# A change to a kernel

A Trainium2 kernel in raw Bass. Each change is traced through the code before it is run; then its result is given, and at the end why.

## The inputs

From the reference program:

~~~python
D_MODEL = 1024
BATCH = 1
SEQ = 256
DEPTH = 2
GRID_W = 64
HEAD_DIM = 64
A_Q_HEADS = 8
A_KV_HEADS = 2
A_GROUP = A_Q_HEADS // A_KV_HEADS
B_HEADS = 4
B_V_DIM = 2 * HEAD_DIM
A_WIDTH = A_Q_HEADS * HEAD_DIM
B_WIDTH = B_HEADS * B_V_DIM
A_Q_COLS = A_Q_HEADS * HEAD_DIM
A_KV_COLS = A_KV_HEADS * HEAD_DIM
B_QK_COLS = 2 * B_HEADS * HEAD_DIM
B_V_COLS = B_HEADS * B_V_DIM
IN_COLS = A_Q_COLS + 2 * A_KV_COLS + 2 * B_QK_COLS + B_V_COLS
N_BRANCH = 2
D_FF = 2816
Q_BLOCK = 128
ROPE_THETA = 10000.0
ROPE_AXIS_DIM = HEAD_DIM // 2
N_ADA = 9
EPS = 1e-6
CTX_LEN = 256
MIX_HALF = D_MODEL // 2
RET_HEADS = 4
RET_DV = MIX_HALF // RET_HEADS
RET_DK = RET_DV // 2
RET_DECAY_BASE = 5
GLA_HEADS = 4
GLA_DV = MIX_HALF // GLA_HEADS
GLA_DK = GLA_DV // 2
GLA_GATE_RANK = 16
GLA_GATE_TAU = 16.0
SCAN_CHUNK = 64
RET_QK = RET_HEADS * RET_DK
RET_V = RET_HEADS * RET_DV
GLA_QK = GLA_HEADS * GLA_DK
GLA_V = GLA_HEADS * GLA_DV
ATT_HEAD_DIM = 64
ATT_Q_HEADS = D_MODEL // ATT_HEAD_DIM
def setup_inputs(seed=0):
    out = dict(first_inputs(seed))
    for name, value in second_inputs(seed + 1).items():
        if name != "x":
            out[name + "_2"] = value
    return out
def setup_inputs(seed=0):
    import zlib
    import numpy as np
    out = dict(_drawn_inputs(seed))
    spreads = {}
    factors = {'ada_b': 4.479,
     'norm_g': 7.278,
     'qk_g': 8.0,
     'lam_p': 8.0,
     'subln_g': 8.0,
     'b_gate': 24.742,
     'final_g': 2.777,
     'ev_gla_gk_b_2': 8.0,
     'ev_gla_norm_g_2': 91.068,
     'od_sink_2': 34.157,
     'ev_ret_theta_2': 6.468}
    for name, (base, spread) in spreads.items():
        noise = np.random.default_rng([zlib.crc32(name.encode()), seed]).standard_normal(out[name].shape)
        drawn = base * np.exp(spread * noise) if base else spread * noise
        out[name] = __import__('jax').numpy.asarray(drawn.astype(out[name].dtype))
    for name, factor in factors.items():
        out[name] = (out[name] * factor).astype(out[name].dtype)
    return out
~~~

## The kernel

This version passes the check below. Parts that the changes do not touch are left out, as marked.

~~~python
from contextlib import ExitStack
import numpy as np
import concourse.bass as bass
from concourse import mybir
F32 = mybir.dt.float32
F32R = mybir.dt.float32r
ALU = mybir.AluOpType
ACT = mybir.ActivationFunctionType
AX_X = mybir.AxisListType.X
P = 128
T = 256
D = 1024
# ... lines 13 to 71 left out
        self.sem, self.name, self.book, self.count = sem, name, book, 0
# ... lines 73 to 80 left out
    def at(self, key):
        if self.book["known"]:
            return self.book[self.name, key]
        return 1
def program(nc, A, out_ap, book):
    ctx = ExitStack()
    with ctx:
# ... lines 88 to 112 left out
        R = ctx.enter_context(nc.psum_tensor("R", [P, 4, 512], F32))
        Y = ctx.enter_context(nc.psum_tensor("Y", [P, 4, 512], F32))
# ... lines 115 to 122 left out
        def part(at, blocks, width=T):
# ... lines 124 to 175 left out
        MODS = {
            "start": ([ada(0, 0), ada(0, 1)], []),
            "F0": ([ada(0, 2)], [ada(0, v) for v in range(3, 8)]),
# ... lines 179 to 199 left out
        PHASES = [("F0", 33), ("in0", 9), ("gate0", 8), ("out0", 8), ("F1", 33),
# ... lines 201 to 209 left out
        for name in ("F0", "F1", "F2", "F3", "Mc", "M0", "M1"):
            pair0[name] = n
            n += 11 if name[0] == "F" else 16
        ff0 = {name: i for i, name in enumerate(("F0", "F1", "F2", "F3", "Mc", "M0", "M1"))}
# ... lines 214 to 216 left out
        mod_step = sem("mod_step")
# ... lines 218 to 225 left out
        lrw_landed = signal("lrw_landed")
        out_landed = sem("out_landed")
        pe_out = signal("pe_out")
        act_out = signal("act_out")
        dve_out = signal("dve_out")
        x_split = signal("x_split")
        drained = signal("drained")
        drained_v = signal("drained_v")
        act_chain, dve_chain, pe_chain = sem("act_chain"), sem("dve_chain"), sem("pe_chain")
        START = 1
        hidp = hid[:].rearrange("p s f t -> p (s f) t")
        words = lambda ap: ap.rearrange("p b t -> p (b t)")
        rstd = hid[:, 2, 1, :]
        EVEN = {
            "proj": part(0, 24), "vtok": part(24, 8),
            "lrw": words(part(32, 1)).rearrange("p (k n) -> p k n", k=8),
            "gkw": arena[0:16, 33 * 256:35 * 256].rearrange("p (a n) -> p a n", a=2),
            "gkb": arena[0:1, 35 * 256:37 * 256].rearrange("p (a n) -> p a n", a=2),
            "eb": words(part(32, 1)), "ei": words(part(33, 1)),
            "kt": [part(34 + i, 2, P) for i in range(2)],
            "la": words(part(37, 4)).rearrange("p (d t f) -> p d t f", d=2, t=2),
            "fin": words(part(41, 4)).rearrange("p (u e) -> p u e", u=8),
            "ke": [words(part(45 + i, 1)) for i in range(2)],
            "sm": [words(hidp[:, 2 * i:2 * i + 2, :]) for i in range(2)],
            "sq": words(hidp[:, 4:6, :]), "lr": hidp[0:16, 4:6, :],
            "sp": [words(part(4 + 2 * i, 2)).rearrange("p (c e) -> p c e", c=4) for i in range(2)],
            "qd": [words(part(16 + i, 1)) for i in range(2)],
            "ki": [words(part(18 + i, 1)) for i in range(2)],
        }
        ODD = {
            "q": part(0, 8), "k": part(8, 2, 512), "v": part(12, 2, 512), "kdup": part(16, 4, 512),
            "vtok": part(24, 4), "p": [part(28 + 4 * i, 2, 512) for i in range(2)],
            "pt": [part(36 + 4 * i, 4) for i in range(2)],
        }
        one_block = lambda at: part(at, 1)[:, 0, :]
        beside_even = (part(24, 8), one_block(45), one_block(46), Y[:, 2, 0:T], Y[:, 3, 0:T])
        beside_mlp = (part(0, 8), one_block(8), one_block(9), R[:, 1, 0:T], R[:, 1, T:2 * T])
        STATS = {"n6": beside_even, "lc0": beside_even, "lx0": beside_mlp, "lc1": beside_mlp,
                 "n0": (part(24, 8), rstd, hid[:, 2, 0, :], None, R[:, 0, 0:T]),
                 "lx2": (nraw[:], one_block(8), one_block(9), R[:, 1, 0:T], R[:, 0, 0:T]),
                 "lx1": (part(24, 8), one_block(32), one_block(33), Y[:, 2, 0:T], Y[:, 3, 0:T])}
        alone = (nraw[:], rstd, hid[:, 2, 0, :], R[:, 1, 0:T], R[:, 0, 0:T])
        stats_of = lambda key: STATS.get(key, alone)
        EVEN_ORDER = (0, 1, 2, 3, 4, 5, 6, 7, 10, 11, 8, 9)
        MLP_LN = {"Mc": ("lx0", resx), "M0": ("lc1", resc)}
        EVEN_LN = {"c": ("n6", resx), "x": ("lc0", resc)}
        block = ctx.enter_context(nc.Block())
        @block.sync
        def _(sp):
            sp.wait_ge(dve_out.sem, dve_out.at("rows_clear0"))
            for g, o, k, c0, w, src in rows:
                sp.dma_start(arena[o:o + k, g * P + c0:g * P + c0 + w], src).then_inc(param_landed, 16)
            small = arena[0:1, 1024:1024 + 16 + 8 + 512]
            sp.dma_start(small[:, 0:16], A["od_sink_2"]).then_inc(param_landed, 16)
            sp.dma_start(small[:, 16:24], A["ev_ret_theta_2"].rearrange("a b c -> a (b c)")).then_inc(param_landed, 16)
            sp.dma_start(small[:, 24:536], A["lam_p"].rearrange("a b c -> (a b c)").rearrange("(a c) -> a c", a=1)).then_inc(param_landed, 16)
            def load(n, src, i=0, shape=(8, 256)):
                if n >= RING or not isinstance(i, int):
                    sp.wait_ge(lo_done, START + n - RING + 1 + 6 * i)
                dst = stage[:, n % RING, :].rearrange("p (a b) -> p a b", a=shape[0])
                sp.dma_start(dst, src).then_inc(chunk_landed[n % RING], 16)
            def cols(w, j, width=256):
                return w.rearrange("(k p) n -> p k n", p=P)[:, :, bass.ds(j * width, width)]
            def down_rows(w, j):
                return w.rearrange("(j f p) n -> j p f n", f=2, p=P)[bass.ds(j, 1), :, :, :] \
                        .rearrange("a p f n -> p (a f) n")
            def table_load(which, after):
                sp.wait_ge(*after)
                a = BASE_W + which * TABLE_W
                sp.dma_start(table[:], A["const"][:, a:a + TABLE_W]).then_inc(table_landed.sem, table_landed.dma(which))
            def ffn(name, l, i):
# ... lines 297 to 302 stand in the diff
                        load(n + 2 + 3 * j, cols(g, 2 * b + (1 + j)), b)
                        load(n + 3 + 3 * j, cols(u, 2 * b + (1 + j)), b)
                        load(n + 4 + 3 * j, down_rows(d, 2 * b + j), b, (2, 1024))
                load(n + 32, down_rows(d, 10), 0, (2, 1024))
            def mlp(name, l):
                n = first[name]
                w1, w2 = A["mlp_w1_2"][l], A["mlp_w2_2"][l]
                load(n, cols(w1, 0))
                with sp.Fori(0, BODIES) as b:
                    for j in range(3):
                        load(n + 1 + 2 * j, cols(w1, 3 * b + (1 + j)), b)
                        load(n + 2 + 2 * j, down_rows(w2, 3 * b + j), b, (2, 1024))
                load(n + 31, down_rows(w2, 15), 0, (2, 1024))
            def linear(name, w, k, at=0, first_chunk=0):
                for c in range(first_chunk, k):
                    load(first[name] + c, cols(w, at + c))
            def mixer(l):
                linear(f"in{l}", A["w_in"][l], 9)
                linear(f"gate{l}", A["w_gate"][l], 8)
                n = first[f"out{l}"]
                for c in range(2):
                    load(n + c, cols(A["w_ba"][l], c, 512), 0, (4, 512))
                for c in range(2):
                    load(n + 2 + c, cols(A["w_bb"][l], c, 512), 0, (4, 512))
                for c in range(4):
                    load(n + 4 + c, cols(A["w_o"][l], c))
            def even_small(which):
                sp.wait_ge(dve_out.sem, dve_out.at(("even_free", which)))
                e = EVEN
                key = lrw_landed
                sp.dma_start(e["lrw"], A["ev_w_in_2"][0].rearrange("(k p) n -> p k n", p=P)[:, :, 3072:3104]).then_inc(key.sem, key.dma((which, 0)))
                sp.dma_start(e["gkw"], A["ev_gla_gk_w_2"][0].rearrange("a r n -> r a n")).then_inc(key.sem, key.dma((which, 1)))
                sp.dma_start(e["gkb"], A["ev_gla_gk_b_2"].rearrange("a b n -> a (b n)")).then_inc(key.sem, key.dma((which, 2)))
            sp.wait_ge(mod_step, 6)
            ffn("F0", 0, 0)
            table_load(0, (param_landed, 16))
            mixer(0)
            ffn("F1", 0, 1)
            ffn("F2", 1, 0)
            mixer(1)
            ffn("F3", 1, 1)
            table_load(1, (dve_out.sem, dve_out.at("table_free")))
            ev = A["ev_w_in_2"][0]
            for c in range(12):
                if c == RING:
                    even_small("c")
                load(first["evc"] + c, cols(ev, EVEN_ORDER[c]))
            linear("evoc", A["ev_w_out_2"][0], 4)
            even_small("x")
            for c in range(12):
                load(first["evx"] + c, cols(ev, EVEN_ORDER[c]))
            linear("evox", A["ev_w_out_2"][0], 4)
            mlp("Mc", 0)
            mlp("M0", 0)
            linear("odc", A["od_w_qkv_2"][0], 2, 4)
            linear("odx", A["od_w_qkv_2"][0], 6)
            linear("odo", A["od_w_out_2"][0], 4)
            mlp("M1", 1)
            for a in range(2):
                sp.wait_ge(act_out.sem, act_out.at(("out", a)))
                sp.dma_start(out_ap[0, a * P:(a + 1) * P, :], words(part(4 * a, 4))).then_inc(out_landed, 16)
            sp.wait_ge(out_landed, 32)
        @block.gpsimd
        def _(pool):
            def mod_load(m, w, l, v, i=0):
                for q in range(4):
                    c = 4 * m + q
                    if c >= 2:
                        pool.wait_ge(mod_step, 2 * (c - 1) + 8 * i)
                    src = w[l].rearrange("(k p) n -> p k n", p=P)[:, 2 * q:2 * q + 2, bass.ds(v * 1024, 1024)]
                    pool.dma_start(modw[:, c % 2, :].rearrange("p (a b) -> p a b", a=2), src).then_inc(mod_landed[c % 2], 16)
# ... lines 374 to 382 left out
        def _(pe):
# ... lines 384 to 409 left out
            def keep_warm(bank, count):
                for _ in range(count):
                    mm(bank, zero.to_broadcast([P, P]), zero.to_broadcast([P, 512]), start=True, stop=True)
# ... lines 413 to 419 left out
            def down_chunk(n, slot, i, opens, ends=None):
                pe.wait_ge(lo_done, START + n + 1 + 6 * i)
                for d in range(8):
# ... lines 423 to 428 left out
                    if ends in MODS and d == 5:
                        turn_mod(ends, mod_first[ends] + len(MODS[ends][0]) + len(MODS[ends][1]) - 1)
                last.then_inc(chunk_used, 1)
            def ffn(name):
# ... lines 433 to 449 left out
                with pe.Fori(0, BODIES) as b:
                    for j in range(2):
                        up_gate(1 + j, n + 2 + 3 * j, b)
                        up(1 + j, n + 3 + 3 * j, b)
                        if j == 0:
                            turn_mod(name, m, b)
# ... lines 456 to 461 left out
            def mlp(name):
# ... lines 463 to 468 left out
                    up_chunk(n, R[:, 0, :], i)
                def down(j, n, i=0):
                    pe.wait_ge(hidden_ready, START + pr + j + 1 + 3 * i)
                    down_chunk(n, j % 3, i, False, name if j == 15 else None)
                up(0, n)
                if name in MLP_LN:
                    mean_sums(*MLP_LN[name])
                zero_y()
                if name in MLP_LN:
                    column_sums(MLP_LN[name][0])
                m = mod_first[name] + len(MODS[name][0]) - 1 if name in MODS else None
                with pe.Fori(0, BODIES) as b:
                    for j in range(3):
                        up(1 + j, n + 1 + 2 * j, b)
                        if j == 0 and m is not None:
                            turn_mod(name, m, b)
                        down(j, n + 2 + 2 * j, b)
                down(15, n + 31)
            def turn_mod(phase, m, i=0, banks=None):
                banks = R[:, 2:4, :] if banks is None else banks
                pe.wait_ge(mod_step, 8 * (m + 1) + 8 * i)
                if m > 0:
                    pe.wait_ge(mod_taken, m + i)
                for k in range(KB):
                    last = nc.tensor.transpose(banks[:, k // 4, (k % 4) * P:(k % 4 + 1) * P], macc_of(phase, m)[:, k * P:(k + 1) * P], ident)
                last.then_inc(mod_turned, 1)
            def column_sums(key):
                src, _, _, _, out = stats_of(key)
                if key == "n6":
                    pe.wait_ge(dve_out.sem, dve_out.at((key, "res", 3)))
                if key in ("lx0", "lc1"):
                    pe.wait_ge(dve_out.sem, dve_out.at((key, "centered", 3)))
                for h in range(4):
                    pe.wait_ge(act_out.sem, act_out.at((key, "sq", h)))
                    for k in range(2 * h, 2 * h + 2):
                        last = mm(out, ones, src[:, k, :], start=k == 0, stop=k == 7, skip_group_check=True)
                last.then_inc(pe_out.sem, pe_out.next((key, "sum")))
            def mean_sums(key, src):
                if key in ("lc0", "lx1"):
                    pe.wait_ge(dve_out.sem, dve_out.at((key, "res", 3)))
                for k in range(8):
                    if k % 2 == 0:
                        pe.wait_ge(dve_out.sem, dve_out.at((key, "res", k // 2)))
                    last = mm(stats_of(key)[3], ones, src[:, k, :], start=k == 0, stop=k == 7, skip_group_check=True)
                last.then_inc(pe_out.sem, pe_out.next((key, "mean")))
            def rms_stat(key):
                column_sums(key)
                if key != "n0":
                    keep_warm(R[:, 1, :], 22)
            def ln_stat(key, res):
                mean_sums(key, res)
                column_sums(key)
                if key != "lx3":
                    keep_warm(R[:, 2, :], 36)
            def transpose(out, src, n=P):
                return nc.tensor.transpose(out, src, ident[0:n, 0:n])
            nparam = 16 * (len(rows) + 4)
            pe.wait_ge(param_landed, nparam)
            pe.wait_ge(dve_out.sem, dve_out.at("rows_clear0"))
            for g in range(groups):
                last = transpose(R[:, 0, g * P:(g + 1) * P], arena[:, g * P:(g + 1) * P])
            last.then_inc(pe_out.sem, pe_out.next("params"))
            for s, (src, res) in enumerate(((arena[:, 2048:4096], resx), (nraw[:].rearrange("p b t -> p (b t)"), resc))):
                v = src.rearrange("p (a d) -> p a d", a=2)
                pe.wait_ge(x_landed, 16 * (s + 1))
                for k in range(KB):
                    for a in range(2):
                        last = transpose(Y[:, k // 2, (k % 2) * T + a * P:(k % 2) * T + (a + 1) * P],
                                         v[:, a, k * P:(k + 1) * P])
                last.then_inc(pe_out.sem, pe_out.next(("turned", s)))
                if s == 0:
# ... lines 540 to 552 stand in the diff
                first_chunk(n, R[:, 0, :], ("in", l))
                qk_banks = ((0, 2, Y[:, 0, :]), (2, 2, Y[:, 1, :]), (4, 1, R[:, 3, 0:T]))
                for c in range(9):
                    if c >= 3:
                        pe.wait_ge(drained.sem, drained.at(("in", l, c - 3)))
                    if c:
                        up_chunk(n + c, R[:, c % 3, :])
                    if c == 3:
                        for g, (a, w, bank) in enumerate(qk_banks):
                            pe.wait_ge(act_out.sem, act_out.at(("hsq", l, g)))
                            mm(bank, K("blk"), words(part(18, 5)[:, a:a + w, :]), start=True, stop=True) \
                                .then_inc(pe_out.sem, pe_out.next(("hsum", l, g)))
                    if c == 4:
                        turn_mod(f"in{l}", mod_first[f"in{l}"], banks=Y[:, 2:4, :])
                    if c == 5:
                        for g, (a, w, bank) in enumerate(qk_banks):
                            pe.wait_ge(dve_out.sem, dve_out.at(("normed", l, g)))
                            mm(bank, K("rot"), words(proj[:, a:a + w, :]), start=True, stop=True) \
                                .then_inc(pe_out.sem, pe_out.next(("rot", l, g)))
                    if c == 7:
                        pe.wait_ge(dve_out.sem, dve_out.at(("roped", l, 2)))
                        for e, sel in enumerate(("sel_even", "sel_odd")):
                            last = mm(R[:, 3, e * T:(e + 1) * T], K(sel), proj[:, 4, :], start=True, stop=True)
                        last.then_inc(pe_out.sem, pe_out.next(("kdup", l)))
                pe.wait_ge(drained.sem, drained.at(("in", l, 8)))
                pe.wait_ge(act_out.sem, act_out.at(("kdup", l)))
                for t in range(2):
                    transpose(R[:, 3, t * P:(t + 1) * P], proj[:, 5, t * P:(t + 1) * P])
                last = None
                for t in range(2):
                    for h in range(4):
                        last = transpose(R[:, t, h * P:(h + 1) * P], proj[:, 14 + h, t * P:(t + 1) * P])
                last.then_inc(pe_out.sem, pe_out.next(("vtok", l)))
                kdup = part(34, 2)
                vtok_a = part(36, 2, P)
                vtok_d = part(37, 2, 512)
                turned = nraw[:].rearrange("p b t -> p (b t)")
                pt_a = turned[:, 0:1024].rearrange("p (h k q) -> p h k q", h=2, k=2)
                pt_d = turned[:, 1024:1536].rearrange("p (k q) -> p k q", k=2)
                prob = lambda s: (part(41, 2), hid[:, 0, :, :]) if s % 2 == 0 else (hid[:, 1, :, :], hid[:, 2, :, :])
                def scores(s):
                    hp, qt = s // 2, s % 2
                    if s >= 2:
                        pe.wait_ge(act_out.sem, act_out.at(("exp", l, s - 2)))
                    for h in range(2):
                        q = proj[64 * h:64 * h + 64, hp, qt * P:(qt + 1) * P]
                        kv = (2 * hp + h) // 4
                        last = mm(R[:, 2 + s % 2, h * T:(h + 1) * T], q, kdup[64 * h:64 * h + 64, kv, :], start=True, stop=True)
                        if h == 0:
                            fence(last)
                    last.then_inc(pe_out.sem, pe_out.next(("sa", l, s)))
                    for m in range(2):
                        f = m * 4 + hp
                        r = 64 * (f % 2)
                        last = mm(Y[:, s % 2, m * T:(m + 1) * T], proj[r:r + 64, 6 + f // 2, qt * P:(qt + 1) * P],
                                  proj[r:r + 64, 10 + f // 2, :], start=True, stop=True)
                    last.then_inc(pe_out.sem, pe_out.next(("sd", l, s)))
                def turn(s):
                    pa, pd = prob(s)
                    pe.wait_ge(dve_out.sem, dve_out.at(("prob", l, s)))
                    if s >= 1:
                        pe.wait_ge(drained.sem, drained.at(("pt", l, s - 1)))
                    for h in range(2):
                        for k in range(2):
                            last = transpose(Y[:, 2, (2 * h + k) * P:(2 * h + k + 1) * P], pa[:, h, k * P:(k + 1) * P])
                    for k in range(2):
                        last = transpose(Y[:, 3, k * P:(k + 1) * P], pd[:, 0, k * P:(k + 1) * P])
                    last.then_inc(pe_out.sem, pe_out.next(("pt", l, s)))
                def values(hp):
                    pe.wait_ge(drained.sem, drained.at(("pt", l, 2 * hp + 1)))
                    if hp >= 1:
# ... lines 624 to 635 left out
                for s in range(8):
                    scores(s)
                    if s == 0:
                        pe.wait_ge(act_out.sem, act_out.at(("vtok", l)))
# ... lines 640 to 644 left out
                    if s == 0:
                        turn_mod(f"in{l}", mod_first[f"in{l}"] + 1, banks=Y[:, 2:4, :])
# ... lines 647 to 653 left out
                for c in range(4):
# ... lines 655 to 669 left out
                    if c == 0:
                        pe.wait_ge(act_out.sem, act_out.at(("osq", l)))
# ... lines 672 to 678 left out
            def even(which):
                e = EVEN
                proj, vtok = e["proj"], e["vtok"]
                E = EVEN
# ... lines 683 to 689 left out
                for c in range(12):
# ... lines 691 to 705 left out
                    if which == "x" and c in (5, 10):
                        turn_mod("evx", mod_first["evx"] + c // 10, banks=Y[:, 2:4, :])
                    if c == 2:
                        pe.wait_ge(act_out.sem, act_out.at(("lr", which)))
# ... lines 710 to 719 left out
                pe.wait_ge(act_out.sem, act_out.at(("la", which)))
# ... lines 721 to 727 left out
                keep_warm(R[:, 0, :], 6)
                def head_out(u):
                    return Y[:, 2 + (u // 2) % 2, :]
                def decays(u):
                    kind, blk, d = u // 4, (u // 2) % 2, u % 2
                    if kind == 1:
                        pe.wait_ge(dve_out.sem, dve_out.at(("la", which)))
                        if u >= 5:
                            pe.wait_ge(act_out.sem, act_out.at(("ee", which, u - 1)))
# ... lines 737 to 759 left out
                def states(u):
                    kind, blk, b = u // 4, (u // 2) % 2, u % 2
                    pe.wait_ge(drained.sem, drained.at(("ke", which, u)))
                    if u == 0:
                        pe.wait_ge(act_out.sem, act_out.at(("vt", which)))
# ... lines 765 to 777 left out
                def outputs(u):
# ... lines 779 to 789 left out
                    for h in range(2):
                        if h == 1:
                            fence(last)
                        for c in range(4):
                            last = mm(o[:, h * T + 64 * c:h * T + 64 * (c + 1)],
                                      E["sp"][b][64 * h:64 * h + 64, c, :],
# ... lines 796 to 798 left out
                def norm_sums(p):
                    pe.wait_ge(act_out.sem, act_out.at(("osq", which, p)))
                    mm(Y[:, p % 2, :], ones, E["sq"], start=True, stop=True) \
                        .then_inc(pe_out.sem, pe_out.next(("osum", which, p)))
                for u in range(8):
# ... lines 804 to 806 left out
                    if u < 3:
                        keep_warm(R[:, 0, :], 3)
# ... lines 809 to 811 left out
                    if u < 3:
                        keep_warm(R[:, 0, :], 3)
# ... lines 814 to 816 left out
                keep_warm(R[:, 0, :], 6)
                n = first["evo" + which]
                pe.wait_ge(act_out.sem, act_out.at(("orstd", which, 2)))
                first_chunk(n, Y[:, 0, :], ("evo", which), lambda: (norm_sums(3), keep_warm(R[:, 0, :], 16)))
                for c in range(1, 4):
                    up_chunk(n + c, Y[:, c, :])
            def odd():
# ... lines 824 to 829 left out
                keep_warm(R[:, 3, :], 36)
# ... lines 831 to 854 left out
                pe.wait_ge(act_out.sem, act_out.at("odvt"))
# ... lines 856 to 858 left out
                pe.wait_ge(act_out.sem, act_out.at("odkdup"))
                def scores(h):
                    r = 64 * (h % 2)
                    if h >= 2:
                        pe.wait_ge(act_out.sem, act_out.at(("odexp", h - 2)))
# ... lines 864 to 900 left out
            ffn("F0")
# ... lines 902 to 919 left out
            for k in range(KB):
                if k % 2 == 0:
                    pe.wait_ge(act_out.sem, act_out.at(("final", "n", k // 2)))
# ... lines 923 to 926 left out
        def _(act):
# ... lines 928 to 933 left out
            def done(ins, key):
                ins.then_inc(act_out.sem, act_out.next(key))
            def conv(n, i=0):
                if isinstance(i, int) and n + 6 * i >= NCH:
                    return
                s = n % RING
                act.wait_ge(chunk_landed[s], 16 * (n // RING + 1) + 32 * i)
                if n >= RING:
                    act.wait_ge(chunk_used, n - RING + 1 + 6 * i)
                nc.scalar.copy(whi[:, s, :], stage[:, s, :]).then_inc(hi_done, 1)
# ... lines 944 to 994 left out
            def squares(key, src, ready):
                nc.scalar.preload_act_table_set(LN_EXP)
                for h in range(4):
                    if key == "n0":
                        act.wait_ge(act_out.sem, act_out.at(("turned", 0)))
# ... lines 1000 to 1037 left out
            for s, res in enumerate((resx, resc)):
                act.wait_ge(pe_out.sem, pe_out.at(("turned", s)))
                done(nc.scalar.copy(res[:].rearrange("p b t -> p (b t)").rearrange("p (b t) -> p b t", b=4), Y[:]), ("turned", s))
# ... lines 1041 to 1051 left out
            def mixer(l):
# ... lines 1053 to 1077 left out
                turned = nraw[:].rearrange("p b t -> p (b t)")
                pt_a = turned[:, 0:1024].rearrange("p (h k q) -> p (h k) q", h=2, k=2)
                pt_d = turned[:, 1024:1536].rearrange("p (k q) -> p k q", k=2)
# ... lines 1081 to 1141 left out
            def even(which):
                E = EVEN
# ... lines 1144 to 1275 left out
            rms("n0", "F0", 0, 0)
            ffn("F0")
# ... lines 1278 to 1312 left out
        def _(dve):
# ... lines 1314 to 1323 left out
            def conv(n, i=0):
                if isinstance(i, int) and n + 6 * i >= NCH:
                    return
                s = n % RING
                dve.wait_ge(hi_done, n + 1 + 6 * i)
                v.tensor_tensor(wlo[:, s, :], stage[:, s, :], whi[:, s, :].bitcast(F32), ALU.subtract).then_inc(lo_done, 1)
            def mod_step_op(phase, m, which, t, i=0):
# ... lines 1331 to 1336 left out
                if t == 0:
                    if m > 1:
                        dve.wait_ge(mod_turned, m + i)
                    v.tensor_scalar(acc, w, cc, None, ALU.mult).then_inc(mod_step, 1)
                else:
                    dve.wait_ge(mod_step, 8 * m + t + 8 * i)
                    v.scalar_tensor_tensor(out=acc, in0=w, scalar=cc, in1=acc, op0=ALU.mult, op1=ALU.add).then_inc(mod_step, 1)
            def mod_single(phase, q, lo, hi):
                for t in range(lo, hi):
                    mod_step_op(phase, mod_first[phase] + q, MODS[phase][0][q][3], t)
# ... lines 1347 to 1350 left out
            def take_mod(m, i=0, banks=None):
                banks = R[:, 2:4, :] if banks is None else banks
                dve.wait_ge(mod_turned, m + 1 + i)
                dst = mcol[:, 8 * m:8 * m + 8] if isinstance(i, int) else mcol[:, bass.ds(8 * i + 8 * m, 8)]
                v.tensor_reduce(dst, banks.rearrange("p a (k n) -> p (a k) n", k=4), AX_X, ALU.add).then_inc(mod_taken, 1)
# ... lines 1356 to 1378 left out
            def ffn(name):
# ... lines 1380 to 1382 left out
                mod_single(name, 0, 0, 4)
# ... lines 1384 to 1386 left out
                mod_single(name, 0, 4, 8)
                with dve.Fori(0, BODIES) as b:
                    for j in range(2):
# ... lines 1390 to 1395 left out
                        if j == 0:
                            take_mod(m, b)
# ... lines 1398 to 1405 left out
            def mlp(name):
# ... lines 1407 to 1412 left out
                if name in MODS:
                    mod_single(name, 0, 6, 8)
# ... lines 1415 to 1419 left out
                def body(b):
                    for j in range(3):
# ... lines 1422 to 1424 left out
                        if name in MODS and j == 0:
                            take_mod(mod_first[name], b)
# ... lines 1427 to 1446 left out
            def ff_residual(name, key, res, gain, chunks):
                for b in range(4):
# ... lines 1449 to 1453 left out
                    if b == 1 and name in MODS:
                        take_mod(mod_first[name] + BODIES)
                        mod_bias(name, BODIES)
            def out_residual(key, n, res, gain, next_split=None, mods=None):
                for b in range(4):
# ... lines 1459 to 1462 left out
                    elif mods is not None:
                        mod_single(mods, 0, 2 * b, 2 * b + 2)
# ... lines 1465 to 1473 left out
            def split_lo(key, src=None, at=0, blocks=KB, q=0):
                src = nraw if src is None else src
                for h in range(blocks // 2):
                    dve.wait_ge(act_out.sem, act_out.at((key, "xhi", q + h)))
# ... lines 1478 to 1485 left out
            def take_root(key, eps):
                dve.wait_ge(act_out.sem, act_out.at((key, "rstd")))
# ... lines 1488 to 1497 left out
                link(v.scalar_tensor_tensor(out=ec("scale"), in0=mc(("ada", l, 3 * i + 1), 0, 8), scalar=1.0,
                                            in1=pc("norm_g", 24 * l + 8 * i, 8), op0=ALU.add, op1=ALU.mult))
                take_root(key, 1e-6)
                normal_split(key, target, resx, lambda k: mc(("ada", l, 3 * i), k))
            def normal_split(key, target, res, shift):
                rs = stats_of(key)[1]
                def normal(q):
                    for k in (2 * q, 2 * q + 1):
                        last = v.scalar_tensor_tensor(out=nraw[:, k, :], in0=res[:, k, :], scalar=ec("scale", k, 1), in1=rs,
                                                      op0=ALU.mult, op1=ALU.mult)
                    done(last, (target, "n", q))
                def lo(q):
                    dve.wait_ge(act_out.sem, act_out.at((target, "xhi", q)))
                    for k in (2 * q, 2 * q + 1):
                        last = v.scalar_tensor_tensor(out=xlo[:, k, :], in0=nraw[:, k, :], scalar=shift(k),
                                                      in1=xhi[:, k, :].bitcast(F32), op0=ALU.add, op1=ALU.subtract)
                    last.then_inc(x_split.sem, x_split.next((target, q)))
                normal(0)
                for q in range(1, 4):
                    normal(q)
                    lo(q - 1)
                lo(3)
            def ln(key, res, layer, i):
                ln_center(key, res)
                ln_finish(key, res, layer, i)
            def ln_center(key, res):
                dve.wait_ge(pe_out.sem, pe_out.at((key, "mean")))
                own((key, "res", 3))
                for h in range(4):
                    x = res[:, 2 * h:2 * h + 2, :]
                    done(v.scalar_tensor_tensor(out=x, in0=wide(stats_of(key)[3], 2), scalar=-1.0 / D, in1=x,
                                                op0=ALU.mult, op1=ALU.add), (key, "centered", h))
            def ln_finish(key, res, layer, i):
                take_root(key, 1e-5)
                link(v.tensor_tensor(res[:], res[:], wide(stats_of(key)[1]), ALU.mult))
                g, b = 16 * layer + 8 * i, 16 * layer + 8 * i
                for k in range(KB):
                    last = v.tensor_scalar(res[:, k, :], res[:, k, :], pc("ln_g", g + k), pc("ln_b", b + k), ALU.mult, ALU.add)
                link(last)
            def ln_modulated(key, res, layer, i, target, which, mod_layer, vec):
                at = 16 * layer + 8 * i
                link(v.scalar_tensor_tensor(out=ec("scale"), in0=mc(("mod", mod_layer, vec + 1, which), 0, 8), scalar=1.0,
                                            in1=pc("ln_g", at, 8), op0=ALU.add, op1=ALU.mult))
                link(v.scalar_tensor_tensor(out=ec("shift"), in0=mc(("mod", mod_layer, vec + 1, which), 0, 8), scalar=1.0,
                                            in1=pc("ln_b", at, 8), op0=ALU.add, op1=ALU.mult))
                done(v.tensor_tensor(ec("shift"), ec("shift"), mc(("mod", mod_layer, vec, which), 0, 8), ALU.add), (target, "shift"))
                take_root(key, 1e-5)
                own((target, "shift"))
                normal_split(key, target, res, lambda k: ec("shift", k, 1))
            def normal_residual(key, res, layer, i):
                at = 16 * layer + 8 * i
                link(v.tensor_tensor(res[:], res[:], wide(stats_of(key)[1]), ALU.mult))
                for k in range(KB):
                    last = v.tensor_scalar(res[:, k, :], res[:, k, :], pc("ln_g", at + k), pc("ln_b", at + k), ALU.mult, ALU.add)
                link(last)
            def modulated(key, res, which, layer, vec, split=True):
                link(v.tensor_scalar(ec("scale"), mc(("mod", layer, vec + 1, which), 0, 8), 1.0, None, ALU.add))
                affine(key, res, lambda k: ec("scale", k, 1), lambda k: mc(("mod", layer, vec, which), k))
                if split:
                    split_lo(key)
                else:
                    own((key, "n", 3))
            for i, count in enumerate((lo_done, gated_done, hidden_ready, act_done)):
                v.memset(stat[:, 72 + i:73 + i], 0.0).then_inc(count, START)
            done(v.memset(arena[:, (groups - 1) * P:groups * P], 0.0), "rows_clear0")
            dve.wait_ge(act_out.sem, act_out.at("cact"))
            mod_single("start", 0, 0, 8)
            dve.wait_ge(pe_out.sem, pe_out.at("params"))
            done(v.tensor_copy(pcol[:], R[:, 0, :]), "pcol")
            small = arena[0:1, 1024:1024 + 536]
            lam = small[:, 24:536].rearrange("p (x a n) -> p x a n", x=4, a=2)
# ... lines 1569 to 1574 stand in the diff
            dve.wait_ge(act_out.sem, act_out.at("lamexp"))
            e = stat[0:1, 0:4].rearrange("p (l a) -> p l a", a=2)
            link(v.tensor_tensor(stat[0:1, 4:6], e[:, :, 1], e[:, :, 0], ALU.subtract))
            for l in range(2):
                lam_init = 0.8 - 0.6 * float(np.exp(-0.3 * l))
# ... lines 1580 to 1585 stand in the diff
            lg = ec("lg_all").rearrange("p (a h) -> p a h", h=2)
            v.tensor_copy(ec("lg")[0:64, :], lg[0:64, :, 0])
# ... lines 1588 to 1597 stand in the diff
                ff_residual(name, key, resx, lambda k: ec("g2x", k, 1), 33)
            def mixer(l):
                n = first[f"in{l}"]
                proj = part(0, 18)
                dve.wait_ge(table_landed.sem, table_landed.at(0))
                cos, sin = cos_sin[:, 0, :], cos_sin[:, 1, :]
                m = mod_first[f"in{l}"]
                qk_banks = ((0, 2, Y[:, 0, :]), (2, 2, Y[:, 1, :]), (4, 1, R[:, 3, 0:T]))
                def rotate(g):
                    a, w, bank = qk_banks[g]
                    own(("normed", l, g))
                    rope(("roped", l, g), ("rot", l, g), proj[:, a:a + w, :], bank, part(28 + a, w), w, cos, sin)
                steps = (2, 2, 2, 2, 1, 2, 1, 1, 3)
                t = 0
                for c in range(9):
                    conv(n + c + 2)
                    if c == 4:
                        take_mod(m, banks=Y[:, 2:4, :])
                        for g, (a, w, _) in enumerate(qk_banks):
                            dve.wait_ge(act_out.sem, act_out.at(("hrstd", l, g)))
                            gain = pcol[:, row_at["qk_g", l, a // 4]:row_at["qk_g", l, a // 4] + 1]
                            done(v.scalar_tensor_tensor(out=words(proj[:, a:a + w, :]), in0=words(proj[:, a:a + w, :]), scalar=gain,
                                                        in1=words(part(23 + a, w)), op0=ALU.mult, op1=ALU.mult), ("normed", l, g))
                    if c == 6:
                        rotate(2)
                        rotate(0)
                    if c == 7:
                        rotate(1)
                    for _ in range(steps[c]):
                        mod_single(f"in{l}", t // 8, t % 8, t % 8 + 1)
                        t += 1
                prob = lambda s: (part(41, 2), hid[:, 0, :, :]) if s % 2 == 0 else (hid[:, 1, :, :], hid[:, 2, :, :])
                dist = qk_table
                def maxima(s):
                    pa, pd = prob(s)
                    o = 20 * (s % 2)
                    h, qt = s // 2, s % 2
                    slope = 2.0 ** (-8.0 * (h + 1) / 4)
                    dve.wait_ge(pe_out.sem, pe_out.at(("sa", l, s)))
                    v.tensor_reduce(stat[:, o:o + 2], R[:, 2 + s % 2, :].rearrange("p (h k) -> p h k", h=2), AX_X, ALU.max)
                    dve.wait_ge(pe_out.sem, pe_out.at(("sd", l, s)))
                    if s >= 2:
                        dve.wait_ge(pe_out.sem, pe_out.at(("pt", l, s - 2)))
                    link(v.scalar_tensor_tensor(out=pd, in0=dist[:, qt, :].unsqueeze(1).to_broadcast([P, 2, T]), scalar=-slope / SCALE,
                                                in1=Y[:, s % 2, :].rearrange("p (m k) -> p m k", m=2), op0=ALU.mult, op1=ALU.add))
                    link(v.tensor_reduce(stat[:, o + 2:o + 4], pd, AX_X, ALU.max))
                    done(v.tensor_scalar(stat[:, o + 4:o + 8], stat[:, o:o + 4], -SCALE, None, ALU.mult), ("max", l, s))
                def normalise(s):
                    pa, pd = prob(s)
                    o = 20 * (s % 2)
                    dve.wait_ge(act_out.sem, act_out.at(("exp", l, s)))
                    link(v.reciprocal(stat[:, o + 12:o + 16], stat[:, o + 8:o + 12]))
                    link(v.tensor_scalar(stat[:, o + 15:o + 16], stat[:, o + 15:o + 16], ec("neglam", l, 1), None, ALU.mult))
                    v.tensor_scalar(pd[:, 0, :], pd[:, 0, :], stat[:, o + 14:o + 15], None, ALU.mult).then_inc(dve_chain, 1)
                    links[0] += 1
                    for h in range(2):
                        v.tensor_scalar(pa[:, h, :], pa[:, h, :], stat[:, o + 12 + h:o + 13 + h], None, ALU.mult)
                    dve.wait_ge(dve_chain, links[0])
                    done(v.scalar_tensor_tensor(out=pd[:, 0, :], in0=pd[:, 1, :], scalar=stat[:, o + 15:o + 16], in1=pd[:, 0, :],
                                                op0=ALU.mult, op1=ALU.add), ("prob", l, s))
                n = first[f"gate{l}"]
                for s in range(8):
                    maxima(s)
                    conv(n + s + 2)
                    normalise(s)
                    if s == 0:
                        take_mod(m + 1, banks=Y[:, 2:4, :])
                        mod_bias(f"in{l}")
                split_lo(("branch_a", l), src=proj[:, 0:4, :], blocks=4)
                n = first[f"out{l}"]
                gates = part(18, 16)
                tmp = part(0, 4)
                for c in range(4):
                    conv(n + c + 2)
                    if c == 1:
                        dve.wait_ge(act_out.sem, act_out.at(("orstd", l)))
# ... lines 1674 to 1706 left out
            def even(which, res):
                E = EVEN
# ... lines 1709 to 1712 left out
                for c in range(12):
# ... lines 1714 to 1720 left out
                    if which == "x":
                        if c < 10:
                            lo, hi = (0, 2, 4, 6, 7, 8)[c % 5], (0, 2, 4, 6, 7, 8)[c % 5 + 1]
                            mod_single("evx", c // 5, lo, hi)
                        if c in (5, 10):
                            take_mod(mod_first["evx"] + c // 10, banks=Y[:, 2:4, :])
                        if c == 10:
                            mod_bias("evx")
                    if c == 4:
                        dve.wait_ge(act_out.sem, act_out.at(("la", which)))
# ... lines 1731 to 1736 left out
                def decays(u):
                    kind, blk, d, b = u // 4, (u // 2) % 2, u % 2, u % 2
                    q, k = proj[:, 12 * kind + blk, :], proj[:, 12 * kind + 2 + blk, :]
                    dve.wait_ge(act_out.sem, act_out.at(("ee", which, u)))
# ... lines 1741 to 1756 left out
                def scan(u):
                    d, b = u % 2, u % 2
                    sp = E["sp"][b]
# ... lines 1760 to 1762 left out
                    if which == "c":
                        link(v.memset(sp[:, order[0], :], 0.0))
                    else:
                        link(v.tensor_copy(sp[:, order[0], :], E["fin"][:, u, :]))
                    for i, c in enumerate(order):
# ... lines 1768 to 1770 left out
                        dst = sp[:, order[i + 1], :] if i < 3 else E["fin"][:, u, :]
                        last = v.scalar_tensor_tensor(out=dst, in0=sp[:, c, :], scalar=col, in1=R[:, 3, c * P:(c + 1) * P],
# ... lines 1773 to 1775 left out
                def y_out(p):
                    kind, blk = p // 2, p % 2
                    dve.wait_ge(act_out.sem, act_out.at(("orstd", which, p)))
# ... lines 1779 to 1810 left out
            def odd():
# ... lines 1812 to 1842 left out
                def normalise(h):
                    o = 20 * (h % 2)
                    dve.wait_ge(act_out.sem, act_out.at(("odexp", h)))
# ... lines 1846 to 1858 left out
            rms("n0", "F0", 0, 0)
            conv(1)
            ffn("F0")
            ada_residual("F0", "n1", 0, 0)
# ... lines 1863 to 1924 left out
~~~

## The check

Each version is built for the chip and then run in the instruction-level simulator with its race detector on. The run must end, and the outputs must be finite and agree with the reference within bounds. A version can fail by a data race, a semaphore race, a deadlock, NaN or inf, wrong values, a read of memory that it has not written, or a refusal by the build. The simulator fills memory that was never written with NaN and refuses most reads of bytes that still belong to an earlier tile.

## Change 1, to the kernel above

~~~diff
--- before.py
+++ after.py
@@ -297,6 +297,8 @@
                 n = first[name]
                 g, u, d = A["ffn_wg"][l, i], A["ffn_wu"][l, i], A["ffn_wd"][l, i]
                 load(n, cols(g, 0))
+                if name == "F0":
+                    sp.wait_ge(mod_step, 14)
                 load(n + 1, cols(u, 0))
                 with sp.Fori(0, BODIES) as b:
                     for j in range(2):
@@ -540,13 +542,14 @@
                     pe.wait_ge(act_out.sem, act_out.at(("turned", 0)))
                     pe.wait_ge(dve_out.sem, dve_out.at("pcol"))
                     rms_stat("n0")
+                    turn_mod("start", 0)
             small = arena[0:1, 1024:1024 + 536]
             mm(R[:, 1, 0:24], ones[0:1, :], small[:, 0:24], start=True, stop=True).then_inc(pe_out.sem, pe_out.next("small"))
+            turn_mod("start", 1)
             pe.wait_ge(dve_out.sem, dve_out.at("lam"))
             mm(R[:, 1, 0:2], ones[0:1, :], stat[0:1, 4:6], start=True, stop=True).then_inc(pe_out.sem, pe_out.next("lam"))
-            turn_mod("start", 0)
-            turn_mod("start", 1)
-            keep_warm(R[:, 1, :], 24)
+            pe.wait_ge(act_out.sem, act_out.at(("turned", 1)))
+            keep_warm(Y[:, 0, :], 24)
             def mixer(l):
                 n = first[f"in{l}"]
                 proj = part(0, 18)
@@ -1569,6 +1572,8 @@
             prod = arena[0:1, 1600:1600 + 256].rearrange("p (x n) -> p x n", x=4)
             link(v.tensor_tensor(prod, lam[:, :, 0, :], lam[:, :, 1, :], ALU.mult))
             done(v.tensor_reduce(stat[0:1, 0:4], prod, AX_X, ALU.add), "lamdot")
+            mod_single("start", 1, 0, 8)
+            take_mod(0)
             dve.wait_ge(pe_out.sem, pe_out.at("small"))
             v.tensor_copy(ec("sink"), R[:, 1, 0:16])
             done(v.tensor_copy(ec("theta"), R[:, 1, 16:24]), "small")
@@ -1580,6 +1585,8 @@
                 last = v.tensor_scalar(stat[0:1, 4 + l:5 + l], stat[0:1, 4 + l:5 + l], -lam_init, None, ALU.add)
                 v.tensor_scalar(ec("sub", l, 1), pc("subln_g", l), 1.0 - lam_init, None, ALU.mult)
             done(last, "lam")
+            conv(0)
+            take_mod(1)
             dve.wait_ge(pe_out.sem, pe_out.at("lam"))
             v.tensor_copy(ec("neglam"), R[:, 1, 0:2])
             dve.wait_ge(act_out.sem, act_out.at("lg"))
@@ -1588,10 +1595,6 @@
             link(v.tensor_copy(ec("lg")[64:128, :], lg[64:128, :, 1]))
             v.tensor_scalar(pc("b_gate", 0, 32), pc("b_gate", 0, 32), 0.5, None, ALU.mult)
             done(v.tensor_scalar(ec("neglg"), ec("lg"), -1.0, None, ALU.mult), "neglg")
-            mod_single("start", 1, 0, 8)
-            take_mod(0)
-            conv(0)
-            take_mod(1)
             mod_bias("start")
             def ada_residual(name, key, l, i):
                 link(v.tensor_scalar(ec("g2x"), mc(("ada", l, 3 * i + 2), 0, 8), 0.5, None, ALU.mult))
~~~

### Trace

1. Hunks in order.
 - SP `ffn`: for F0 only, `sp.wait_ge(mod_step, 14)` between `load(n)` and `load(n + 1)`.
 - PE setup: `turn_mod("start", 0)` moves up behind `rms_stat("n0")`, and `turn_mod("start", 1)` behind the "small" matmul. Both write R banks 2 and 3. The 24 warm matmuls move from R bank 1 to Y bank 0 behind a wait for `("turned", 1)`.
 - DVE after "lamdot": `mod_single("start", 1, 0, 8)` and `take_mod(0)` arrive.
 - DVE after "lam": `conv(0)` and `take_mod(1)` arrive.
 - DVE after "neglg": those four calls leave; `mod_bias("start")` stays.

2. Can SP wait for ever at 14? Each modulation adds 8 to `mod_step`: start 0 gives 1 to 8, start 1 gives 9 to 16. The parameter DMAs precede `ffn("F0")` in SP's stream. Weight chunks for modulation come from the Pool queue, where chunk c waits for `2 * (c - 1)`; chunk 7 asks for 12. None of this needs F0's second ring load. Step 14 is the sixth of start 1, ahead of `take_mod(0)`. No cycle passes through SP.

3. First transpose. `turn_mod("start", 0)` waits for `8 * (0 + 1)` = 8, delivered by DVE's first `mod_single`, before DVE waits for "params". With m = 0 there is no `mod_taken` wait. Does it overwrite something in R2 or R3? Printed setup uses are "params" in R0, n0's sum in R0, and "small" and "lam" in R1. The two banks have no printed setup reader until `take_mod`.

4. DVE at `take_mod(0)`: it waits for `mod_turned` 1. PE reaches that after `rms_stat("n0")`, which needs ACT's squares. The passing order already has PE doing n0 before "small", so ACT cannot need "small" before those squares. "lamdot" and "pcol" are issued before the new DVE wait, so an ACT wait on either is served. This wait closes.

5. Second transpose: it asks for `mod_step` 16 and `mod_taken` 1. DVE supplies both before it waits for "small", and PE has issued "small" before this call. `mod_taken` 1 also orders DVE's read of R2/R3 before the new writes. `take_mod(1)` waits for `mod_turned` 2, which PE gives before it waits for "lam". Neither engine waits on something the other has placed later.

6. Is the accumulator of start 0 still needed when start 1 is written? `if m > 1` skips the wait for m = 1. The earlier order likewise made start 1 before any wait on turn 0, yet needed both: PE transposed 0 with only step 8 required. So `macc_of` must separate the two. Its definition is left out; whether the second lies over bytes that the x transposes still read cannot be settled from printed lines.

7. DVE `conv(0)` needs `hi_done` 1: `hi_done` starts at 0, and `n + 1` = 1. ACT's `conv(0)` needs chunk 0, loaded before the new SP wait. Could ACT place its `conv(0)` behind a DVE event now later than the DVE wait, such as "neglg"? ACT's setup order is left out. The printed need is only theta from "small" for "lg", issued earlier. `lo_done` still rises in order, chunk 0 before `conv(1)`.

8. R bank 1. "small" is read by DVE, then "lam" is signalled, and PE waits for "lam" before overwriting. The next reader is `v.tensor_copy(ec("neglam"), R[:, 1, 0:2])`. Formerly the warm matmuls into R1 were held by `mod_taken` 1, issued after that copy. That protection is gone, but so are the writes: warm matmuls now use Y0. F0's products need normalised x, whose `x_split` DVE signals after the copy and after linked operations in `rms`; its exact first wait is left out.

9. Y bank 0: ACT's copy of all Y is the last reader, keyed `("turned", 1)`. PE signals its producer before the warm matmuls, and now waits for ACT's completion. Each of the warm matmuls has `start=True`, so none of them accumulates; later Y work is on the same PE queue, whose matmuls the Trainium skill's PSUM page says complete in program order.

10. `mod_bias("start")` reads what `take_mod` wrote. Formerly `take_mod(1)` stood right in front, so its body, left out, had to carry its own wait; more instructions lie between now. The signal keys keep their order: no `next` call moved on any engine.

11. Nothing printed fails. The riskiest new access is the 24 matmuls into Y0, closed by `pe.wait_ge(act_out.sem, act_out.at(("turned", 1)))`. Residual doubt lies in the place of start 1's accumulator and ACT's unseen setup order. A pass is the forecast.

Verdict before the run: it passes the check (chance of passing: 80 in 100).

### Result

The version passed the check.

## Why change 1 passed

A near version failed with a data race:

~~~text
PsumBankConflict: PSUM bank conflict (core 0): DVE READ(R) and the earlier PE WRITE(R) both use PSUM bank 1, partitions 0-31, and nothing orders them: the earlier instruction is PE instruction #81 and engine DVE is only synchronized with PE instructions through #62.
Prior Instruction I-1180 :  PE Matmult out=[dt.float32@R_set+512:[[2048, 128], [1, 512]]] in=[dt.bfloat16@base_set+3334:[[3344, 128], [0, 512]], dt.bfloat16@base_set+3334:[[3344, 128], [0, 128]]] start_tensor_calc=True stop_tensor_calc=True tile_size=(128, 128) tile_position=(0, 0) 
[cut]
~~~

From that version to this one:

~~~diff
--- before.py
+++ after.py
@@ -298,4 +298,6 @@
                 g, u, d = A["ffn_wg"][l, i], A["ffn_wu"][l, i], A["ffn_wd"][l, i]
                 load(n, cols(g, 0))
+                if name == "F0":
+                    sp.wait_ge(mod_step, 14)
                 load(n + 1, cols(u, 0))
                 with sp.Fori(0, BODIES) as b:
@@ -547,5 +549,6 @@
             pe.wait_ge(dve_out.sem, dve_out.at("lam"))
             mm(R[:, 1, 0:2], ones[0:1, :], stat[0:1, 4:6], start=True, stop=True).then_inc(pe_out.sem, pe_out.next("lam"))
-            keep_warm(R[:, 1, :], 24)
+            pe.wait_ge(act_out.sem, act_out.at(("turned", 1)))
+            keep_warm(Y[:, 0, :], 24)
             def mixer(l):
                 n = first[f"in{l}"]
~~~

The riskiest place is R bank 1. PE's "lam" matmul writes `R[:, 1, 0:2]`, and DVE later executes `v.tensor_copy(ec("neglam"), R[:, 1, 0:2])`. In the passing kernel the 24 warm matmuls also wrote R bank 1, but PE reached them only after `turn_mod("start", 1)`, whose `pe.wait_ge(mod_taken, m + i)` asked for 1. DVE gave that in `take_mod(0)`, issued after the copy. The change moves both turns ahead of "lam" and `take_mod(0)` ahead of the copy, so that wait can be met before the copy and no longer holds the warm matmuls behind it.

The near version kept `keep_warm(R[:, 1, :], 24)` right after "lam". Its message names a DVE read of R bank 1 against PE instruction #81, a matmul with `start_tensor_calc=True` and broadcast inputs, with DVE synchronized only through #62. The DVE read is likely the neglam copy, and #62 likely the "lam" matmul.

This version writes `Y[:, 0, :]` instead. The reader there is ACT's copy of `Y[:]`, and `pe.wait_ge(act_out.sem, act_out.at(("turned", 1)))` holds PE until it is done. The rule comes from the message: unordered accesses by two engines to one bank and the same partitions conflict. The PSUM page says the same hazard is an error on the chip; that is not run.

The trace in hindsight. Step 8 decided it: it found that the wait for `mod_taken` 1 had guarded the neglam copy and that the writes had left R bank 1; step 9 closed the new bank.

Step 7 is false in "The printed need is only theta": no printed ACT line uses theta. DVE's printed waits name "lamexp" as well as "lg", and what ACT needs for either is left out.

Steps 6, 7 and 10 rest on left-out lines (`macc_of`, ACT's setup order, `mod_bias`), and step 8 on F0's unseen first wait. The pass settles these for the simulator: no overwritten accumulator or cycle was reported. The other counts hold: 14 is the sixth step of start 1, and chunk 7 asks for 12.

To carry over. When a block with a semaphore wait moves earlier on an engine, check which later writes that wait had also been holding back, here warm matmuls into a PSUM bank that DVE still reads; if they go to another bank, find that bank's last reader and the wait on it.
